# A change to a kernel

A Trainium2 kernel in raw Bass. Each change is traced through the code before it is run; then its result is given, and at the end why.

## The inputs

From the reference program:

~~~python
D_MODEL = 1024
BATCH = 1
SEQ = 512
DEPTH = 2
HG_HEADS = 4
HG_DIM = 128
HG_WIDTH = HG_HEADS * HG_DIM
HG_CHUNK = 64
NSA_HEADS = 8
NSA_KV_HEADS = 2
NSA_GROUP = NSA_HEADS // NSA_KV_HEADS
NSA_DIM = 64
NSA_WIDTH = NSA_HEADS * NSA_DIM
NSA_KV_WIDTH = NSA_KV_HEADS * NSA_DIM
CMP_LEN = 32
CMP_STRIDE = 16
CMP_HIDDEN = 256
SLC_LEN = 64
SLC_TOP = 16
SLC_QBLOCK = 32
WINDOW = 512
SWA_QBLOCK = 128
N_BRANCH = 3
MIX_WIDTH = HG_WIDTH + NSA_WIDTH
D_FF = ((8 * D_MODEL + 3 * 256 - 1) // (3 * 256)) * 256
ROPE_THETA = 10000.0
RMS_EPS = 1e-6
NEG = -1e30
FORCED_SCORE = 1e9
IN_SPLITS = (HG_WIDTH, HG_WIDTH, HG_WIDTH, HG_WIDTH, NSA_WIDTH,
             NSA_KV_WIDTH, NSA_KV_WIDTH, NSA_KV_WIDTH, NSA_KV_WIDTH, NSA_KV_WIDTH, NSA_KV_WIDTH,
             NSA_HEADS * N_BRANCH)
IN_WIDTH = sum(IN_SPLITS)
IN_SPLIT_POINTS = tuple(int(v) for v in np.cumsum(IN_SPLITS)[:-1])
DEPTH_2 = 1
HEAD_DIM = 64
FOX_HEADS = 8
FOX_WIDTH = FOX_HEADS * HEAD_DIM
DIFF_HEADS = 4
def setup_inputs(seed=0):
    out = dict(first_inputs(seed))
    for name, value in second_inputs(seed + 1).items():
        if name != "x":
            out[name + "_2"] = value
    return out
def setup_inputs(seed=0):
    import zlib
    import numpy as np
    out = dict(_drawn_inputs(seed))
    spreads = {}
    factors = {'hg_lb_logits': 5.621,
     'q_gain': 4.261,
     'k_gain': 4.115,
     'cmp_pe_k': 3.168,
     'g_mix_2': 3.455,
     'b_fgate_2': 4.58,
     'lambda_q2_2': 3.255,
     'lambda_k2_2': 8.0,
     'g_diff_sub_2': 7.875,
     'g_cross_2': 8.0,
     'g_mem_2': 8.0,
     'g_ffn_2': 2.915,
     'b_group_2': 8.0,
     'b_expert_2': 8.0,
     'g_final_2': 2.757}
    for name, (base, spread) in spreads.items():
        noise = np.random.default_rng([zlib.crc32(name.encode()), seed]).standard_normal(out[name].shape)
        drawn = base * np.exp(spread * noise) if base else spread * noise
        out[name] = __import__('jax').numpy.asarray(drawn.astype(out[name].dtype))
    for name, factor in factors.items():
        out[name] = (out[name] * factor).astype(out[name].dtype)
    return out
~~~

## The kernel

This version passes the check below. Parts that the changes do not touch are left out, as marked.

~~~python
from contextlib import ExitStack
import numpy as np
import concourse.bass as bass
from concourse import mybir
F32 = mybir.dt.float32
F32R = mybir.dt.float32r
BF16 = mybir.dt.bfloat16
I32 = mybir.dt.int32
ALU = mybir.AluOpType
ACT = mybir.ActivationFunctionType
AX = mybir.AxisListType
P = 128
# ... lines 13 to 18 left out
CMP_N = (T - 32) // 16 + 1
# ... lines 20 to 33 left out
T_WO = 34
T_FFI = 42
T_FFO = 86
T_LAYER = 108
B_FQ, B_FK, B_FV, B_DQ, B_DK, B_DV, B_GA, B_CK, B_CV = 0, 4, 8, 12, 16, 20, 24, 40, 42
B_AB, B_WO, B_CQ, B_CO, B_TILES = 44, 52, 60, 62, 64
NTILES = DEPTH * T_LAYER + B_TILES
# ... lines 41 to 46 stand in the diff
OVB = OVER + 1
NBLK = NEXP + OVB + 2
EMPTY = 8192.0
K_ONES, K_BEFORE, K_TID = (2 + QT) * P, (3 + QT) * P, (4 + QT) * P
K_GRAM = K_TID + 8
TWO_PI = 2 * np.pi
ROPES = 7
EV = dict(
# ... lines 55 to 61 left out
    f=4, ln=4, kd=4, kqexp=4, ediff=4, eexp=4, e=4, gram=16, at=16, qk=4,
# ... lines 63 to 74 left out
def build(nc, ring_w, xT_in, cols_in, misc_in, tabs_in, masks_in, par_in, sel_in, pos_in, memT_in, gfin_in,
          w_gate, w_up, w_down, hm_dram, y_dram, out):
    ctx = ExitStack()
    with ctx:
        def sb(name, shape, dt=F32):
            return ctx.enter_context(nc.sbuf_tensor(name, shape, dt))
        PS = ctx.enter_context(nc.psum_tensor("PS", [P, 8, 512], F32))
        xT = sb("xT", [P, KO, T])
# ... lines 83 to 86 left out
        xraw = sb("xraw", [P, 2 * KO * T])
# ... lines 88 to 90 left out
        ring = sb("ring", [P, RING, 1024])
        whi, = aliased(F32R, ("whi", [P, 2, 1024]))
        whi_f = sb("whi_f", [P, 2, 1024])
        wsm = sb("wsm", [P, 2, 7 * 24 + P], F32R)
        cols = sb("cols", [P, DEPTH, NCOL])
        lcol = sb("lcol", [P, NCOL])
        misc_all = sb("misc_all", [P, DEPTH, MISC])
        misc = sb("misc", [P, MISC])
# ... lines 99 to 105 stand in the diff
        lnb = sb("lnb", [P, T])
        cos, sin = tabs[:, 0:T], tabs[:, T:2 * T]
        ones_d, ones_h, ones_64, rotm, ident = (mats[:, i * P:i * P + P] for i in range(5))
        valid0 = mats[:, 5 * P:5 * P + 1]
        ident_b = maskb[:, 0:P]
        causal_b = maskb[:, P:2 * P]
        arena_r, = aliased(F32R, ("arena_r", [P, ARENA]))
        arena = sb("arena", [P, ARENA])
        def at_(off, *shape):
            n = int(np.prod(shape))
            assert off + n <= ARENA, (off, n)
            v = arena[:, off:off + n]
            if len(shape) == 2:
                v = v.rearrange("p (a b) -> p a b", b=shape[1])
            elif len(shape) == 3:
                v = v.rearrange("p (a b c) -> p a b c", b=shape[1], c=shape[2])
            elif len(shape) == 4:
                v = v.rearrange("p (a b c d) -> p a b c d", b=shape[1], c=shape[2], d=shape[3])
            return v
        kT = at_(3584, 4, T)
        qT = at_(5632, 4, T)
        mixT = at_(3584, 8, T)
# ... lines 128 to 134 stand in the diff
        VC = at_(19968, 2, 4, 64)
        E = at_(0, LEVELS, T)
        craw = at_(18944, 2, T)
        keT = at_(7680, 3, 4, P)
        Sst = at_(7680 + 1536, 4, P)
        qst = [[arena_r[:, 1024 * j + T * g:1024 * j + T * g + T] if j < 3 else xl[:, g, :] for g in range(2)]
# ... lines 141 to 147 left out
        act = at_(0, FFC, T)
        sqe = at_(0, KO, T)
        sq8 = at_(12288, KO, T)
        fq, fk, fv = at_(0, 4, T), at_(2048, 4, T), at_(4096, 4, T)
        dq, dk, dv = at_(6144, 4, T), at_(8192, 4, T), at_(10240, 4, T)
        sga = at_(12288, 16, T)
        msq = at_(16384, KO, MEM)
# ... lines 155 to 157 left out
        yg = [at_(1024 * i, D) for i in range(2 * QT)]
# ... lines 159 to 163 left out
        turned = PS[:, 0:2, :].rearrange("p c (a b) -> p (c a) b", b=P)
        sil, hid_tok = xn[TB:P, 2, :], xn[TB:P, 3, :]
        hT = [xn[:, 4, 4 * TB * u:4 * TB * u + 4 * TB].rearrange("p (a b) -> p a b", b=TB) for u in range(2)]
        memn = sb("memn", [P, KO, MEM])
        ftmp = sb("ftmp", [P, 2, T])
        ekb_r, = aliased(F32R, ("ekb_r", [P, 4, T]))
# ... lines 170 to 176 stand in the diff
        qgn = sb("qgn", [P, 4, T])
        first_down = (whi_f[:, :, :].rearrange("p a b -> p (a b)"), qgn[:, :, :].rearrange("p a b -> p (a b)"))
        qg, qnb = qgn[:, 0:2, :], qgn[:, 2:4, :]
        rrs = sb("rrs", [P, 2, T])
        rstd = rrs[:, 0, :]
        hsb = (rrs[:, 0, :], rrs[:, 1, :])
        Pr8 = (ftmp[:, 0, :], ftmp[:, 1, :], rrs[:, 1, :], qgn[:, 1, :], qgn[:, 3, :], rrs[:, 0, :], lnb, qgn[:, 0, :])
        PT4 = (sq2[:, 0, :], sq2[:, 1, :], gtmp[:, 0:T], gtmp[:, T:2 * T])
# ... lines 185 to 189 left out
        hid = sb("hid", [P, 2, 2, 62])
        kcr = sb("kcr", [P, 32])
        nmx = sb("nmx", [P, 4, 4])
        Lt = sb("Lt", [P, 2, 24])
        Rc = sb("Rc", [P, 24])
        gates = sb("gates", [P, QT, 24])
        lb = sb("lb", [P, DEPTH, 4])
        lbl = sb("lbl", [P, 8])
        lnl = sq2[:, 0, 0:P].rearrange("p (a b) -> p a b", b=64)
        sems = {k: ctx.enter_context(nc.semaphore(k)) for k in EV}
# ... lines 200 to 208 left out
        v_ch = ctx.enter_context(nc.semaphore("v_ch"))
# ... lines 210 to 212 left out
        sel = gtmp[:, :].rearrange("p (a b) -> p a b", b=P)
# ... lines 214 to 216 left out
        small = sb("small", [P, 16])
        cqT = gtmp[:, :].rearrange("p (a b) -> p a b", b=T)
# ... lines 219 to 226 left out
        pos = sb("pos", [P, 2, QT])
        wts = sb("wts", [P, 2, QT])
        slot8 = sb("slot8", [P, 3, 2 * QT])
        idxi = sb("idxi", [P, 2], I32)
        idyi = sb("idyi", [P, 2], I32)
# ... lines 232 to 234 left out
        ovi = sb("ovi", [P, 24], I32)
# ... lines 236 to 242 left out
        MS = {k: ctx.enter_context(nc.semaphore("m_" + k)) for k in (
# ... lines 244 to 246 left out
            "gm", "useD")}
        MS.update({k: [ctx.enter_context(nc.semaphore(f"m_{k}{u}")) for u in range(n)]
                   for k, n in (("xg", 2), ("wG", 4), ("wU", 4), ("wD", 4), ("wS", 2), ("yd", 2), ("yg", QT))})
        def lin(i, u, mult=1, c=0):
# ... lines 251 to 255 left out
        def blocks(eng, body, first, end):
            body(first // 2, 0, False, True)
            body(first // 2, 1, True, True)
            with eng.Fori(first // 2 + 1, end // 2 - 1) as i:
# ... lines 260 to 265 left out
        def nth(name, l, n):
            return l * EV[name] + (n + CREDIT.get(name, 0))
        NSA_BANKS = (0, 1, 7)
        NSA_QT = 18
        def nsa_items():
            items = []
            for qt in range(QT):
                q = slice(qt * P, qt * P + P)
                n = P * (qt + 1)
                bank = 5 + (qt + 1) % 2
                for br in range(2):
                    for h in (0, 4, 1, 5, 2, 6, 3, 7):
# ... lines 278 to 282 left out
                        items.append(dict(kind="full", qt=qt, n=n, sc=sc, nb=qt + 1, pv=pv, gate=3 * h + 1 + br))
                    if br:
                        continue
                    for g in range(2):
                        half = slice(64 * g, 64 * g + 64)
                        sc = [(0, P, ident_b, maskb[:, 2 * P + qt * P:3 * P + qt * P])]
                        for j in range(4):
                            sc.append((32 * j, 32 * j + CMP_N, qr[half, j, q], kcr[half, 0:CMP_N]))
                        pv = [(PS[64 * g:64 * g + 64, bank, P * j:P * j + P], VC[:, g, j, :], 0) for j in range(4)]
                        items.append(dict(kind="cmp", qt=qt, n=P, sc=sc, nb=1, pv=pv, g=g))
            full = cmp = 0
            for k, it in enumerate(items):
# ... lines 295 to 301 left out
        def block2_pairs():
            pairs, turn, scaled = [], 0, 0
            for qt in range(QT):
                qs, n = slice(qt * P, qt * P + P), P * (qt + 1)
                for j in range(8):
                    i, fox, its = j % 4, j >= 4, []
                    for c in range(2):
                        half = slice(64 * c, 64 * c + 64)
                        qq, kk = (fq, fk) if fox else (dq, dk)
                        sc = [(0, n, qq[half, i, qs], kk[half, i, 0:n])]
                        if fox:
                            sc.append((0, n, sel_r[:, 2 * i + c, :], negc_r[:, 0:n]))
                        its.append(dict(k=2 * len(pairs) + c, sc=sc + [(n - P, n, ident_b, causal_b)]))
                    nt = 2 if fox else 1
                    pairs.append(dict(m=len(pairs), qt=qt, n=n, nb=qt + 1, fox=fox, i=i, its=its, turns=range(turn, turn + nt),
# ... lines 317 to 320 left out
        def cross_pairs(m0, turn, scaled):
            pairs = []
            for m in range(8):
                qt, i = m // 2, m % 2
                its = []
                for c in range(2):
                    half = slice(64 * c, 64 * c + 64)
                    its.append(dict(k=2 * (m0 + m) + c, sc=[(0, MEM, cqT[half, i, qt * P:qt * P + P], ckT[half, i, :])]))
                pairs.append(dict(m=m0 + m, qt=qt, n=MEM, nb=2, fox=True, i=i, its=its,
# ... lines 330 to 357 left out
        done = slice(0, (QT - 1) * P)
        y_mix = [(fq if j < 4 else dq)[:, j % 4, done] for j in range(8)]
        last_q = slice((QT - 1) * P, QT * P)
        block = ctx.enter_context(nc.Block())
        @block.sync
        def _(sp):
# ... lines 364 to 368 left out
            def load_tiles(first, end):
                with sp.Fori(first // RING, end // RING) as i:
# ... lines 371 to 376 left out
            sp.dma_start(maskb[:, :].bitcast(mybir.dt.uint16), masks_in).then_inc(s_tab, 16)
            load_tiles(RING, PARAMS2_AT)
            sp.dma_start(par[:, 0:M_END], par_in).then_inc(sems["b_in"], 16)
            sp.dma_start(gtmp[:, 0:T].bitcast(I32), pos_in).then_inc(sems["b_in"], 16)
# ... lines 381 to 383 left out
            def load(w, i, u, e, h, free=False):
                if not free:
                    sp.wait_ge(MS["useD" if w == "D" else "gm"], lin(i, u, 2, h - 3))
                half = slice(2048 * h, 2048 * h + 2048)
# ... lines 388 to 435 left out
        def _(pool):
            def split(base, t, second=None):
                pool.wait_ge(slot[t % RING], base * (16 // RING) + 16 * (t // RING + 1))
                hi = whi[:, t % 2, :] if second is None else second
                if second is None:
# ... lines 441 to 452 left out
            def decayed(l, h, half):
# ... lines 454 to 456 left out
                for j in range(LEVELS)[4 * half:4 * half + 4]:
                    w = 64 >> j
                    e = E[:, j, :].rearrange("p (n two w) -> p n two w", two=2, w=w)
                    kv = kT[:, h, :].rearrange("p (n two w) -> p n two w", two=2, w=w)
                    qv = qT[:, h, :].rearrange("p (n two w) -> p n two w", two=2, w=w)
# ... lines 462 to 465 left out
            with pool.Fori(0, DEPTH) as l:
                base = l * T_LAYER
                for t in range(T_FFI):
                    for j, at in enumerate(DECAYED_AT):
                        if at == t:
# ... lines 471 to 543 left out
        def _(act_e):
# ... lines 545 to 593 left out
            def evac(l, t):
# ... lines 595 to 598 left out
                if t < 4:
                    ins = nc.scalar.activation(kT[:, t, :], src, ACT.Sigmoid)
                elif t < 8:
                    ins = nc.scalar.activation(qT[:, t - 4, :], src, ACT.Silu)
# ... lines 603 to 609 left out
            def step(l, kind, i):
# ... lines 611 to 628 left out
                elif kind == "decay":
                    ln_exp_tables()
                    act_e.wait_ge(sems["ediff"], nth("ediff", l, i + 1))
                    nc.scalar.activation(E[:, :, :], E[:, :, :], ACT.Exp).then_inc(sems["eexp"], 1)
                elif kind == "hi" and i == 3:
                    act_e.wait_ge(sems["tile"], nth("tile", l, T_HI + 4))
                    for st in range(4):
                        nc.scalar.activation(Vh[:, st, :], PS[:, 2 + st, :], ACT.Identity).then_inc(sems["vh"], 1)
# ... lines 637 to 664 left out
                elif kind == "qs":
                    act_e.wait_ge(sems["rope"], nth("rope", l, i + 1))
                    if i < 3:
                        act_e.wait_ge(sems["gram"], nth("gram", l, 16))
                    else:
                        act_e.wait_ge(sems["tile"], nth("tile", l, T_V + 2))
                    for g in range(2):
                        own = slice(64 * g, 64 * g + 64)
                        ins = nc.scalar.activation(qst[i][g][own, :], qr[own, i, :], ACT.Identity)
                    ins.then_inc(sems["qh"], 1)
                elif kind == "ks":
                    act_e.wait_ge(sems["rope"], nth("rope", l, 4 + i + 1))
                    act_e.wait_ge(sems["tile"], nth("tile", l, T_V + 2))
                    for g in range(2):
                        own = slice(64 * g, 64 * g + 64)
                        for rows in (own, slice(64 - 64 * g, 128 - 64 * g)):
                            ins = nc.scalar.activation(kst[i][g][0][rows, :], kr[own, i, :], ACT.Identity)
# ... lines 682 to 935 left out
            def xgt_a(i, u):
                act_e.wait_ge(MS["xt"], lin(i, u, 1, 1))
                act_e.wait_ge(MS["gm"], lin(i, u, 2, -2))
                nc.scalar.activation(xgT[u % 2], turned[:, :, 0:TB], ACT.Identity).then_inc(MS["xea"], 1)
            def silu(i, u):
                act_e.wait_ge(MS["gm"], lin(i, u, 2, 2))
# ... lines 942 to 971 left out
        def _(v):
            ch = {"base": 0, "n": 0}
            def v_step():
                ch["n"] += 1
                return ch["base"] + ch["n"]
# ... lines 977 to 988 left out
            def step(l, kind, i):
# ... lines 990 to 1009 left out
                elif kind == "gate_h":
                    v.wait_ge(sems["evac"], nth("evac", l, i + 1))
                    nc.vector.tensor_scalar(ftmp[:, i % 2, :], kT[:, i, :], lcol[:, C_LB + 4 + i:C_LB + 5 + i],
                                                  lcol[:, C_LB + i:C_LB + i + 1], ALU.mult, ALU.add).then_inc(v_ch, 1)
                    v.wait_ge(v_ch, v_step())
                    nc.vector.tensor_scalar(kT[:, i, :], ftmp[:, i % 2, :], -1.0, 1.0, ALU.mult, ALU.add
# ... lines 1016 to 1030 left out
                elif kind == "decay":
                    if i >= 1:
                        v.wait_ge(sems["gram"], nth("gram", l, 4 * i))
                    for j in range(LEVELS):
                        w = 64 >> j
                        e = E[:, j, :].rearrange("p (n two w) -> p n two w", two=2, w=w)
                        bv = bT[:, i, :].rearrange("p (n two w) -> p n two w", two=2, w=w)
                        ref = bv[:, :, 0, w - 1:w].broadcast_to([P, T // (2 * w), w])
                        nc.vector.tensor_tensor(e[:, :, 0, :], ref, bv[:, :, 0, :], ALU.subtract)
                        ins = nc.vector.tensor_tensor(e[:, :, 1, :], bv[:, :, 1, :], ref, ALU.subtract)
                    ins.then_inc(sems["ediff"], 1)
                elif kind == "gram":
# ... lines 1043 to 1053 stand in the diff
                    v.wait_ge(sems["kqexp"], nth("kqexp", l, i + 1))
                    v.wait_ge(sems["e"], nth("e", l, i + 1))
                    v.wait_ge(sems["gram"], nth("gram", l, 4 * i + 4))
                    nc.vector.tensor_copy(ebl[:, i, :],
                                          ebuf[:, i % 2, :].rearrange("p (c t) -> p c t", t=P)[:, :, P - 1])
                    nc.vector.tensor_tensor(qT[:, i, :], qT[:, i, :], ebuf[:, i % 2, :], ALU.mult)
                    nc.vector.tensor_tensor(kT[:, i, :], kT[:, i, :], kdb[:, i % 2, :], ALU.mult
                                            ).then_inc(sems["qk"], 1)
# ... lines 1062 to 1068 left out
                elif kind == "rr":
# ... lines 1070 to 1076 left out
                    nc.vector.tensor_tensor(gtmp[:, 0:n], src, sn, ALU.mult)
                    nc.vector.tensor_tensor(gtmp[:, T:T + n], qnb[:, i % 2, 0:n], cs, ALU.mult).then_inc(v_ch, 1)
                    v.wait_ge(v_ch, v_step())
                    nc.vector.tensor_tensor(dst, gtmp[:, 0:n], gtmp[:, T:T + n], ALU.add).then_inc(sems["rope"], 1)
# ... lines 1081 to 1092 left out
                elif kind == "cmpo":
                    v.wait_ge(sems["vc"], nth("vc", l, 1))
                    for j in range(4):
                        rows = slice(32 * j, 32 * j + CMP_N)
                        ins = nc.vector.tensor_copy(VC[rows, :, j, :],
                                                    PS[rows, 6, P:2 * P].rearrange("p (g d) -> p g d", d=64))
                    ins.then_inc(sems["vcc"], 1)
                elif kind == "ql":
                    v.wait_ge(sems["qh"], nth("qh", l, i + 1))
                    for g in range(2):
                        own, other = slice(64 * g, 64 * g + 64), slice(64 - 64 * g, 128 - 64 * g)
                        ins = nc.vector.tensor_tensor(qst[i][g][other, :], qr[own, i, :], qst[i][g][own, :], ALU.subtract)
                    ins.then_inc(sems["ql"], 1)
                elif kind == "kl":
                    v.wait_ge(sems["kh"], nth("kh", l, i + 1))
                    for g in range(2):
                        own = slice(64 * g, 64 * g + 64)
                        for rows in (own, slice(64 - 64 * g, 128 - 64 * g)):
                            ins = nc.vector.tensor_tensor(kst[i][g][1][rows, :], kr[own, i, :], kst[i][g][0][own, :],
# ... lines 1112 to 1117 left out
                elif kind == "state":
                    if i < 3:
# ... lines 1120 to 1122 left out
                        for h in range(4):
                            d = PS[:, 5, P * h:P * h + P]
                            if i == 0:
                                ins = nc.vector.tensor_copy(Sst[:, h, :], d)
                            else:
                                ins = nc.vector.scalar_tensor_tensor(out=Sst[:, h, :], in0=Sst[:, h, :],
# ... lines 1129 to 1144 left out
                elif kind == "ffn":
                    def hidden_pair(j):
                        v.wait_ge(sems["rstd"], nth("rstd", l, 2))
                        for u in range(2):
# ... lines 1149 to 1152 left out
                            nc.vector.tensor_tensor(gtmp[:, T * u:T * u + T], PS[:, 2 * u + 1, :], rstd, ALU.mult
# ... lines 1154 to 1156 left out
                            nc.vector.tensor_tensor(act[:, j * 2 + u, :], sq2[:, u, :], gtmp[:, T * u:T * u + T],
# ... lines 1158 to 1177 left out
            def step2(kind, i):
# ... lines 1179 to 1190 left out
                elif kind == "angles":
                    ang, kf = gtmp[:, 0:T], gtmp[:, T:2 * T]
# ... lines 1193 to 1222 left out
                elif kind == "lam":
# ... lines 1224 to 1227 left out
                    nc.vector.tensor_reduce(small[:, 0:2], lnl[:, :, :], AX.X, ALU.add).then_inc(sems["dve_once"], 1)
# ... lines 1229 to 1253 left out
                elif kind == "rr":
# ... lines 1255 to 1258 left out
                    nc.vector.tensor_tensor(gtmp[:, 0:T], PS[:, 7, :], sin, ALU.mult)
                    nc.vector.tensor_tensor(gtmp[:, T:2 * T], qnb[:, i % 2, :], cos, ALU.mult).then_inc(v_ch, 1)
                    v.wait_ge(v_ch, v_step())
                    nc.vector.tensor_tensor(dst, gtmp[:, 0:T], gtmp[:, T:2 * T], ALU.add).then_inc(sems["rope"], 1)
# ... lines 1263 to 1267 left out
                elif kind == "merge":
                    for c in range(8):
# ... lines 1270 to 1274 left out
                        nc.vector.tensor_tensor(gtmp[:, 0:T], sga[:, c, :], PS[:, b, :], ALU.mult)
                        nc.vector.tensor_tensor(gtmp[:, T:2 * T], sga[:, 8 + c, :], PS[:, b + 1, :], ALU.mult
                                        ).then_inc(v_ch, 1)
                        v.wait_ge(v_ch, v_step())
                        nc.vector.tensor_tensor(merged[:, c, :], gtmp[:, 0:T], gtmp[:, T:2 * T], ALU.add
# ... lines 1280 to 1326 left out
            def cmp_scaled(l, it):
# ... lines 1328 to 1331 left out
                nc.vector.tensor_reduce(tot, pr, AX.X, ALU.add).then_inc(v_ch, 1)
# ... lines 1333 to 1343 left out
            def attend_nsa(l):
                for s in range(len(NSA) + NSA_V + 2):
                    it = item_at(NSA, s)
                    if it:
                        k, n = it["k"], it["n"]
                        v.wait_ge(sems["sc"], nth("sc", l, k + 1))
                        if it["kind"] == "cmp":
# ... lines 1351 to 1353 left out
                            nc.vector.tensor_reduce(nmx[:, k % 4, :], scores, AX.X, ALU.max).then_inc(v_ch, 1)
# ... lines 1355 to 1359 left out
                        else:
                            nc.vector.tensor_reduce(nmx[:, k % 4, 0:1], PS[:, NSA_BANKS[k % 3], 0:n], AX.X, ALU.max,
# ... lines 1362 to 1394 left out
                    if qt is not None:
                        v.wait_ge(sems["yh"], nth("yh", l, qt + 1))
                        cols = slice(qt * P, qt * P + P)
                        nc.vector.tensor_tensor(otl[:, :, cols], PS[:, 5 + (qt + 1) % 2, :].rearrange(
                            "p (j t) -> p j t", t=P), oth[:, :, cols], ALU.subtract).then_inc(sems["ofree"], 1)
            def maxes(l, pr, bank_of):
                for it in pr["its"]:
                    k = it["k"]
                    v.wait_ge(sems["sc"], nth("sc", l, k + 1))
                    nc.vector.tensor_reduce(nmx[:, k % 4, 0:1], PS[:, bank_of(k), 0:pr["n"]], AX.X, ALU.max, negate=True
# ... lines 1405 to 1460 left out
            def attend_cross(l):
                for m in range(len(CROSS) + B2_V):
# ... lines 1463 to 1471 left out
                    if m >= 4 and m % 2 == 0:
                        qt = m // 2 - 2
                        qs = slice(qt * P, qt * P + P)
# ... lines 1475 to 1508 left out
            assert ch["n"] == V_FIRST, ch["n"]
            v.wait_ge(s_in, 16)
            with v.Fori(0, DEPTH) as l:
                ch["n"] = 0
                ch["base"] = l * V_CH + V_FIRST
                for kind, i in DVE_STEPS:
                    step(l, kind, i)
                assert ch["n"] == V_CH, ch["n"]
            ch["n"] = 0
            ch["base"] = DEPTH * V_CH + V_FIRST
# ... lines 1519 to 1527 left out
            gm, gs, prm, v1, v2, dd = (rt[:, 16 + 4 * j:20 + 4 * j] for j in (0, 2, 3, 4, 5, 1))
# ... lines 1529 to 1538 left out
            red(gm, g4, AX.X, ALU.max).then_inc(v_ch, 1)
            v.wait_ge(v_ch, v_step())
            ge = rt[:, 0:16].rearrange("p (q g) -> p q g", g=4)
            tt(ge, g4, gm.unsqueeze(2).broadcast_to([P, 4, 4]), ALU.subtract).then_inc(MS["rq"], 1)
# ... lines 1543 to 1546 left out
            tt(pri, g4, gm.unsqueeze(2).broadcast_to([P, 4, 4]), ALU.is_equal).then_inc(v_ch, 1)
# ... lines 1548 to 1550 left out
            red(prm, pri, AX.X, ALU.max).then_inc(v_ch, 1)
# ... lines 1552 to 1565 left out
            def first_best(vmax, oh):
                red(vmax, em[:, :, :], AX.X, ALU.max).then_inc(v_ch, 1)
# ... lines 1568 to 1572 left out
                red(prm, tmpe[:, :, :], AX.X, ALU.max).then_inc(v_ch, 1)
# ... lines 1574 to 1589 left out
            more = gtmp[:, 0:7 * NEXP].rearrange("p (e j) -> p e j", j=7)
# ... lines 1591 to 1593 left out
            red(ovc, more, AX.X, ALU.add).then_inc(v_ch, 1)
# ... lines 1595 to 1615 left out
            for k, oh in enumerate((oh1, oh2)):
                tt(tmpe[:, :, :], rnk[:, :, :], oh[:, :, :], ALU.mult).then_inc(v_ch, 1)
                v.wait_ge(v_ch, v_step())
                red(pos[:, k, :], tmpe[:, :, :], AX.X, ALU.add).then_inc(v_ch, 1)
# ... lines 1620 to 1628 left out
            red(blkno, reach[:, :, 1:], AX.X, ALU.add).then_inc(v_ch, 1)
# ... lines 1630 to 1657 left out
            j8 = gtmp[:, 0:512].rearrange("p (j e) -> p j e", e=NEXP)
            j8b = gtmp[:, 512:1024].rearrange("p (j e) -> p j e", e=NEXP)
# ... lines 1660 to 1670 left out
            red(small[:, 0:16], j8, AX.X, ALU.add).then_inc(v_ch, 1)
# ... lines 1672 to 1676 left out
            red(gs, ge, AX.X, ALU.add).then_inc(v_ch, 1)
# ... lines 1678 to 1732 left out
        def _(pe):
            mm = nc.tensor.matmul
            def mm3(out, a, b, start, stop, skip_group_check=False):
                mm(out, a[0], b[0], start=start, stop=False, skip_group_check=skip_group_check)
                mm(out, a[0], b[1], start=False, stop=False, skip_group_check=skip_group_check)
                return mm(out, a[1], b[0], start=False, stop=stop, skip_group_check=skip_group_check)
            def weights(t, cols):
                return whi[:, t % 2, cols], wlo[:, t % RING, cols]
            def feature_major(l, out, t, wait, wait_low=None):
                if wait is None:
                    for c in range(KO):
                        ins = mm3(out, weights(t, slice(c * P, c * P + P)), (xh[:, c, :], xl[:, c, :]),
                                  start=(c == 0), stop=(c == 7))
                    return ins
                for c in range(KO):
                    pe.wait_ge(sems["xh"], nth("xh", l, wait + c + 1))
                    for w in weights(t, slice(c * P, c * P + P)):
# ... lines 1750 to 1754 left out
            def step(l, kind, i):
# ... lines 1756 to 1760 left out
                elif kind == "hi":
                    if i == 0:
                        pe.wait_ge(sems["at"], nth("at", l, 16))
                    pe.wait_ge(sems["split"], nth("split", l, T_HI + i + 1))
                    for k in range(2):
                        ko = 2 * i + k
                        for st in range(4):
                            ins = mm3(PS[:, 2 + st, :], [x[:, ko, st * P:st * P + P] for x in (xh, xl)],
                                      weights(T_HI + i, slice(k * T, k * T + T)), start=(ko == 0), stop=(ko == 7))
                    ins.then_inc(sems["tile"], 1)
                elif kind == "v":
# ... lines 1772 to 1774 left out
                    for k in range(4):
                        ko = 4 * i + k
                        for st in range(4):
                            a = [x[:, ko, st * P:st * P + P] for x in (xh, xl)]
                            b = weights(T_V + i, slice(k * 256, k * 256 + 256))
                            for j, (x, w) in enumerate(((a[0], b[0]), (a[0], b[1]), (a[1], b[0]))):
                                ins = mm(PS[:, 2 + st // 2, 256 * (st % 2):256 * (st % 2) + 256], x, w,
                                         start=(ko == 0 and j == 0 and st % 2 == 0), stop=(ko == 7 and j == 2),
                                         skip_group_check=True)
                    ins.then_inc(sems["tile"], 1)
                elif kind == "gram":
# ... lines 1786 to 1800 stand in the diff
                        pe.wait_ge(sems["evac"], nth("evac", l, 12 + i + 1))
                    else:
                        pe.wait_ge(sems["kce"], nth("kce", l, 1))
                    pe.wait_ge(sems["rrstd"], nth("rrstd", l, i))
                    dst = PS[:, 6, 0:n] if i < 6 else PS[:, 5, 256:256 + n]
                    mm(dst, ones_64, sq2[:, i % 2, 0:n], start=True, stop=True).then_inc(sems["stat"], 1)
                elif kind == "rr":
# ... lines 1808 to 1823 left out
                elif kind == "cmpt":
# ... lines 1825 to 1832 left out
                    for pr in range(4 * q, 4 * q + 4):
# ... lines 1834 to 1836 left out
                        for hc in range(2):
                            of = 2 * CMP_N * hc
                            w = (pr % 4) * 256 + hc * P
                            ins = mm(PS[:, 1 - kv, of:of + 2 * CMP_N], ring[:, (T_CMP + i) % RING, w:w + P],
                                     rhs, start=(pr == 0 and hc == 0), stop=(pr == 15), skip_group_check=True)
# ... lines 1842 to 1859 left out
                elif kind == "ket":
# ... lines 1861 to 1865 left out
                    for h in range(4):
                        ins = nc.tensor.transpose(PS[:, 5 - i % 2, h * P:h * P + P], kT[:, h, i * P:i * P + P], ident)
                    ins.then_inc(sems["ket"], 1)
                elif kind == "state":
# ... lines 1870 to 1874 left out
                        pe.wait_ge(sems["s"], nth("s", l, i))
                    if i >= 2:
                        pe.wait_ge(sems["oc"], nth("oc", l, i - 1))
                    if i < 3:
                        pe.wait_ge(sems["kec"], nth("kec", l, i + 1))
                        for h in range(4):
                            ins = mm(PS[:, 5, h * P:h * P + P], keT[:, i, h, :], Vh[:, i, h * P:h * P + P],
                                     start=True, stop=True)
# ... lines 1883 to 1891 stand in the diff
                    if i == 0:
                        pe.wait_ge(sems["vn"], nth("vn", l, 2))
                    if i >= 2:
                        pe.wait_ge(sems["hrs"], nth("hrs", l, i - 1))
                    mm(PS[:, 2 + i % 2, :], ones_h, sq2[:, i % 2, :], start=True, stop=True).then_inc(sems["hst"], 1)
                elif kind == "attention":
                    pe.wait_ge(s_tab, 32)
# ... lines 1899 to 1939 left out
            def step2(kind, i):
# ... lines 1941 to 1961 left out
                elif kind == "tok":
# ... lines 1963 to 1965 left out
                    for q in range(nt):
                        pe.wait_ge(sems["split"], nth("split", l, t0 + q + 1))
                        for k in range(2):
                            ko = 2 * q + k
                            for st in range(4):
                                toks, of = slice(st * P, st * P + P), slice(k * T, k * T + T)
# ... lines 1972 to 1985 left out
                elif kind == "merge":
                    pe.wait_ge(sems["yl"], 10)
                    for c in range(8):
# ... lines 1989 to 1994 left out
                        for k in range(8):
                            ins = mm3(PS[:, b + k // 4, :], weights(B_AB + c, slice(k * P, k * P + P)),
# ... lines 1997 to 2018 left out
            def kouter_pair(l, t, k, first, second, buf=None, streamed=True):
                buf = k % 2 if buf is None else buf
                halves = ((whi[:, t % 2, :], t, buf), (second, t + 1, 1 - buf))
                for j, c in PAIR:
# ... lines 2023 to 2027 left out
                    of = slice(c * P, c * P + P)
                    ins = mm3(PS[:, c, :], (hi[:, of], wlo[:, w % RING, of]), (xs[:, b, 0, :], xs[:, b, 1, :]),
                              start=first and j == 0, stop=j == 1)
# ... lines 2031 to 2034 left out
            def kouter(l, wait_t, t, k, first, last, chunks=range(8), buf=None):
# ... lines 2036 to 2039 left out
                for c in chunks:
                    ins = mm3(PS[:, c, :], weights(t, slice(c * P, c * P + P)), (xs[:, buf, 0, :], xs[:, buf, 1, :]),
                              start=first, stop=bool(last))
# ... lines 2043 to 2047 left out
            def scores(l, pr, bank_of, nb):
# ... lines 2049 to 2051 left out
                for it in its:
                    lo, hi, lhsT, rhs = it["sc"][0]
                    ins = mm(PS[:, bank_of(it["k"]), lo:hi], lhsT, rhs, start=True, stop=(len(it["sc"]) == 1),
                             skip_group_check=True)
                    if len(it["sc"]) == 1:
                        ins.then_inc(sems["sc"], 1)
                for it in its:
                    for j, (lo, hi, lhsT, rhs) in enumerate(it["sc"][1:]):
                        ins = mm(PS[:, bank_of(it["k"]), lo:hi], lhsT, rhs, start=False, stop=(j == len(it["sc"]) - 2),
                                 skip_group_check=True)
                        if j == len(it["sc"]) - 2:
                            ins.then_inc(sems["sc"], 1)
            def nsa_scores(l, it):
# ... lines 2065 to 2073 left out
                for j, (lo, hi, lhsT, rhs) in enumerate(it["sc"]):
                    ins = mm(PS[:, NSA_BANKS[k % 3], lo:hi], lhsT, rhs, start=(j == 0), stop=(j == len(it["sc"]) - 1),
                             skip_group_check=True)
# ... lines 2077 to 2088 left out
            def pv_pair(l, one, two):
                pe.wait_ge(sems["pt"], nth("pt", l, two["k"] + 1))
                qt, first = one["qt"], one["k"] % NSA_QT == 0
                if one["k"] == 0:
                    pe.wait_ge(sems["vcc"], nth("vcc", l, 1))
                if first and qt >= 2:
                    pe.wait_ge(sems["ofree"], nth("ofree", l, qt - 1))
                n = len(one["pv"])
                for i in range(n):
                    for it in (one, two):
                        o, w, b = it["pv"][i]
                        ins = mm(o, w, PT4[it["k"] % 4][:, b * P:b * P + P], start=first and i == 0,
                                 stop=it["k"] % NSA_QT >= NSA_QT - 2 and i == n - 1, skip_group_check=True)
# ... lines 2102 to 2124 left out
            def mix_part(l, c, j):
# ... lines 2126 to 2129 left out
                ins = mm3(PS[:, c, :], weights(t, slice(of, of + P)), (oth[:, j, :], otl[:, j, :]),
                          start=(j == 0 and c < 6), stop=(j == 3), skip_group_check=True)
                if j == 3:
                    ins.then_inc(sems["tile" if c % 2 else "res"], 1)
            def turn_rows(l, pr, Pr):
                if not pr["fox"]:
                    pe.wait_ge(sems["mixtok"], nth("mixtok", l, 4 * pr["qt"] + pr["i"] + 1))
                for j, t in enumerate(pr["turns"]):
# ... lines 2138 to 2145 left out
            def products(l, pr, values, bank, PT):
                i, nb = pr["i"], pr["nb"]
                pe.wait_ge(sems["pt"], nth("pt", l, pr["turns"][-1] + 1))
                for kb in range(nb):
                    for j, t in enumerate(pr["turns"]):
# ... lines 2151 to 2155 left out
                        ins = mm(o, w, PT[t % 4][:, kb * P:kb * P + P], start=(i == 0 and kb == 0), stop=(kb == nb - 1),
                                 skip_group_check=True)
# ... lines 2158 to 2221 left out
            def out_part(l, c, k, bank):
# ... lines 2223 to 2230 left out
                ins = mm3(PS[:, bank, :], weights(t, slice(of, of + P)), (woh[k], wol[k]), start=(k == 0),
                          stop=(k == 3 and c < 6), skip_group_check=True)
                if k == 3:
                    ins.then_inc(sems["tile" if c % 2 else "wpart"], 1)
            def gate_part(l, n):
# ... lines 2236 to 2240 left out
                for c in (2 * q, 2 * q + 1):
                    ins = mm3(PS[:, 2, :], weights(t, slice(c * P, c * P + P)), (xh[:, c, :], xl[:, c, :]),
# ... lines 2243 to 2253 left out
            ones_b, before_b = maskb[:, K_ONES:K_ONES + P], maskb[:, K_BEFORE:K_BEFORE + P]
# ... lines 2255 to 2262 left out
            for qt in range(QT):
                for j, half in enumerate((lnb, ftmp[:, 0, :])):
# ... lines 2265 to 2300 left out
            def gate_up(i, u):
                pe.wait_ge(MS["xea"], lin(i, u, 1, 1))
                pe.wait_ge(MS["hm"], lin(i, u, 1, 0))
                for h in range(2):
                    pe.wait_ge(MS["wG"][2 * (u % 2) + h], (i + u // 2) * 16 + 16)
                    pe.wait_ge(MS["wU"][2 * (u % 2) + h], (i + u // 2) * 16 + 16)
                    for c in range(4 * h, 4 * h + 4):
                        of = slice(T * c, T * c + T)
# ... lines 2309 to 2311 left out
                    ins.then_inc(MS["gm"], 1)
# ... lines 2313 to 2319 left out
            def down(i, u, quarters=range(4), bank=5):
# ... lines 2321 to 2324 left out
                first = isinstance(i, int) and i == u == 0
                for k in quarters:
                    if first:
# ... lines 2328 to 2330 left out
                    w = first_down[k // 2][:, 1024 * (k % 2):1024 * (k % 2) + 1024] if first else (
# ... lines 2332 to 2381 left out
    + [("trig", 0), ("feat", 7), ("flog", 0), ("tok", 0)]
    + [("feat", 8), ("msq", 0), ("feat", 9), ("rr", 0), ("feat", 10), ("rr", 1), ("feat", 11), ("norm", 1), ("rr", 2)]
    + [x for i in range(12, 16) for x in (("feat", i), ("rr", i - 9))] + [("tok", 1), ("rr", 7)]
    + [("attention", 0), ("merge", 0), ("kouter", 0), ("norm", 2), ("feat", 34), ("feat", 35), ("cross", 0),
       ("kouter", 1), ("norm", 3)])
PAIR = [(0, 0), (0, 1)] + [x for c in range(2, 8) for x in ((0, c), (1, c - 2))] + [(1, 6), (1, 7)]
PARAMS2_AT = 204
DECAYED_AT = [7, 9, 13, 13, 17, 17, 20, 20]
A_CH = 2 + ROPES + 4
V_FIRST = 4
V_CH = 110 + V_FIRST
def lhs_tile(w):
    return w.reshape(KO, P, -1).transpose(1, 0, 2)
def ring_tiles(a):
    out = np.zeros((NTILES, P, 1024), np.float32)
    for l in range(DEPTH):
        w, base = a["w_in"][l], l * T_LAYER
        hq, hf, hi, hg, nq, kc, vc, ks, vs, kw, vw = (w[:, o:o + n] for o, n in (
            (0, 512), (512, 512), (1024, 512), (1536, 512), (2048, 512), (2560, 128), (2688, 128), (2816, 128),
            (2944, 128), (3072, 128), (3200, 128)))
        for i in range(4):
# ... lines 2403 to 2412 left out
        for j, x in enumerate((a["cmp_w1_k"][l], a["cmp_w1_v"][l])):
# ... lines 2414 to 2444 left out
def block2_params(a):
# ... lines 2446 to 2453 left out
    for j, name in enumerate(("lambda_q1_2", "lambda_k1_2", "lambda_q2_2", "lambda_k2_2")):
# ... lines 2455 to 2463 left out
def layer_columns(a):
    out = np.zeros((P, DEPTH, NCOL), np.float32)
    for l in range(DEPTH):
# ... lines 2467 to 2470 left out
        for j, br in enumerate((1, 2, 0)):
            out[:, l, C_KG + (j + 1) % 3] = np.tile(a["k_gain"][l][br], 2)
        for j, pe in enumerate((a["cmp_pe_k"][l], a["cmp_pe_v"][l])):
# ... lines 2474 to 2487 left out
def constants():
# ... lines 2489 to 2495 left out
        if m % 64 < 32:
            rot[m + 32, m] = -1.0
        else:
            rot[m - 32, m] = 1.0
    valid = np.zeros((P, P))
    valid[31:, 0] = 1.0
# ... lines 2502 to 2511 stand in the diff
    for qt in range(QT):
        n = np.arange(P) % 32
        ok = (n[None, :] < CMP_N) & (n[None, :] * 16 + 31 <= tok[qt][:, None])
        masks.append(np.where(ok, 0.0, NEG))
    masks += [np.ones((P, P)), s < t]
    tid = np.zeros((P, 8))
    tid[:, 0] = p
    tid[:, 1:1 + QT] = np.arange(QT) * P
    masks += [tid] + gm
# ... lines 2521 to 2552 left out
~~~

## The check

Each version is built for the chip and then run in the instruction-level simulator with its race detector on. The run must end, and the outputs must be finite and agree with the reference within bounds. A version can fail by a data race, a semaphore race, a deadlock, NaN or inf, wrong values, a read of memory that it has not written, or a refusal by the build. The simulator fills memory that was never written with NaN and refuses most reads of bytes that still belong to an earlier tile.

## Change 1, to the kernel above

~~~diff
--- before.py
+++ after.py
@@ -41,6 +41,7 @@
 C_MIX, C_FFN, C_GN, C_QG, C_KG, C_PE, C_LB, NCOL = 0, 8, 16, 17, 18, 21, 85, 93
 ARENA = 20480
 LEVELS = 7
+GRAM = LEVELS * 64
 MISC = 8 * 24 + 2 * 2 * 64
 M_MIX, M_MEM, M_CROSS, M_FFN, M_SUB, M_FREQ, M_BF, M_WF, M_LAM, M_WGE, M_BGE, M_IOTA, M_E, M_P, M_Q, M_END = (
     0, 8, 16, 24, 32, 33, 34, 35, 99, 355, 643, 679, 807, 839, 840, 848)
@@ -99,7 +100,7 @@
         tabs_r, = aliased(F32R, ("tabs_r", [P, 2 * T]))
         tabs = sb("tabs", [P, 2 * T])
         mats = sb("mats", [P, 5 * P + 1])
-        maskb = sb("maskb", [P, K_GRAM + 8 * P], BF16)
+        maskb = sb("maskb", [P, K_GRAM + GRAM], BF16)
         eps = sb("eps", [P, 4])
         grp = eps[:, 2:4]
         sq2 = sb("sq2", [P, 2, T])
@@ -128,7 +129,8 @@
         bT = at_(7680, 4, T)
         sgT = at_(9728, 4, T)
         Vh = at_(11776, 4, T)
-        AT = at_(13824, 16, P)
+        AT = at_(13824, 16, 64)
+        AT0 = at_(13824 + 1024, 16, 64)
         qr = at_(15872, 4, T)
         kr = at_(17920, 2, T)
         Vn = at_(18944, 4, 256)
@@ -170,7 +172,7 @@
         ekb = sb("ekb", [P, 4, T])
         ebuf, kdb = ekb[:, 0:2, :], ekb[:, 2:4, :]
         ebl = sb("ebl", [P, 4, 4])
-        gmask = maskb[:, K_GRAM:K_GRAM + 8 * P]
+        gmask = maskb[:, K_GRAM:K_GRAM + GRAM]
         one = sb("one", [P, 1])
         gtmp = sb("gtmp", [P, 8 * P])
         xs, = aliased(F32R, ("xs", [P, 2, 2, T]))
@@ -1043,11 +1045,11 @@
                     if i == 0:
                         v.wait_ge(s_tab, 32)
                     v.wait_ge(sems["gram"], nth("gram", l, i + 1))
-                    b = 2 + 2 * (i % 2)
-                    nc.vector.tensor_tensor(gtmp[:, :], PS[:, b:b + 2, :].rearrange("p a b -> p (a b)"),
-                                            gmask, ALU.mult).then_inc(v_ch, 1)
+                    b = 2 + i % 4
+                    nc.vector.tensor_tensor(gtmp[:, 0:GRAM], PS[:, b, 0:GRAM], gmask, ALU.mult).then_inc(v_ch, 1)
+                    nc.vector.tensor_copy(AT0[0:64, i, :], PS[0:64, b, GRAM:GRAM + 64])
                     v.wait_ge(v_ch, v_step())
-                    nc.vector.tensor_reduce(AT[:, i, :], gtmp[:, :].rearrange("p (l t) -> p t l", t=P),
+                    nc.vector.tensor_reduce(AT[:, i, :], gtmp[:, 0:GRAM].rearrange("p (l t) -> p t l", t=64),
                                             AX.X, ALU.add).then_inc(sems["at"], 1)
                     v.wait_ge(sems["at"], nth("at", l, i + 1))
                 elif kind == "qk":
@@ -1786,15 +1788,16 @@
                     h, c = i // 4, i % 4
                     if c == 0:
                         pe.wait_ge(sems["e"], nth("e", l, h + 1))
-                    if i >= 2:
-                        pe.wait_ge(sems["at"], nth("at", l, i - 1))
-                    b = 2 + 2 * (i % 2)
-                    t = slice(c * P, c * P + P)
+                    if i >= 4:
+                        pe.wait_ge(sems["at"], nth("at", l, i - 3))
+                    b = 2 + i % 4
+                    first, second = (slice(c * P + 64 * hb, c * P + 64 * hb + 64) for hb in range(2))
+                    mm(PS[0:64, b, GRAM:GRAM + 64], E[:, 0, first], E[:, 0, second], start=True, stop=True)
                     for j in range(LEVELS):
-                        mm(PS[:, b + j // 4, (j % 4) * P:(j % 4) * P + P], E[:, j, t], E[:, j, t],
-                           start=True, stop=True)
-                    mm(PS[:, b + 1, 3 * P:4 * P], kT[:, h, t], qT[:, h, t], start=True, stop=True
-                       ).then_inc(sems["gram"], 1)
+                        for hb, t in enumerate((first, second)):
+                            a, x = (E[:, j + 1, t], E[:, j + 1, t]) if j < LEVELS - 1 else (kT[:, h, t], qT[:, h, t])
+                            ins = mm(PS[64 * hb:64 * hb + 64, b, 64 * j:64 * j + 64], a, x, start=True, stop=True)
+                    ins.then_inc(sems["gram"], 1)
                 elif kind == "rs":
                     n = T if i < 6 else CMP_N
                     if i < 6:
@@ -1883,9 +1886,14 @@
                         ins.then_inc(sems["ds"], 1)
                     for h in range(4):
                         o = PS[:, 6 + i % 2, h * P:h * P + P]
-                        ins = mm(o, Vh[:, i, h * P:h * P + P], AT[:, 4 * h + i, :], start=True, stop=(i == 0))
+                        for rows in (slice(0, 64), slice(64, P)):
+                            mm(o[:, rows], Vh[rows, i, h * P:h * P + P], AT[rows, 4 * h + i, :], start=True, stop=False,
+                               skip_group_check=True)
+                        ins = mm(o[:, 64:P], Vh[0:64, i, h * P:h * P + P], AT0[0:64, 4 * h + i, :], start=False,
+                                 stop=(i == 0), skip_group_check=True)
                         if i:
-                            ins = mm(o, Sst[:, h, :], qT[:, h, i * P:i * P + P], start=False, stop=True)
+                            ins = mm(o, Sst[:, h, :], qT[:, h, i * P:i * P + P], start=False, stop=True,
+                                     skip_group_check=True)
                     ins.then_inc(sems["osum"], 1)
                 elif kind == "hn":
                     pe.wait_ge(sems["hsq"], nth("hsq", l, i + 1))
@@ -2502,10 +2510,11 @@
     mats = [np.full((P, P), 1.0 / D), np.full((P, P), 1.0 / P), ones_64, rot, np.eye(P), valid]
     s, t = p[:, None], p[None, :]
     gm = []
-    for j in range(LEVELS):
+    s64, t64 = s % 64, t[:, 0:64]
+    for j in range(1, LEVELS):
         w = 64 >> j
-        gm.append((s // (2 * w) == t // (2 * w)) & (s // w % 2 == 0) & (t // w % 2 == 1))
-    gm.append(s == t)
+        gm.append((s64 // (2 * w) == t64 // (2 * w)) & (s64 // w % 2 == 0) & (t64 // w % 2 == 1))
+    gm.append(s64 == t64)
     tabs = np.concatenate([np.cos(ang), np.sin(ang)] + mats, 1).astype(np.float32)
     tok = np.arange(T).reshape(QT, P)
     masks = [np.eye(P), np.where(t > s, NEG, 0.0)]
~~~

### Trace

1. The hunks, in order.
 - `GRAM = LEVELS * 64` is a new constant, 448.
 - `maskb` becomes `K_GRAM + GRAM` wide, 576 bf16 columns narrower.
 - `AT` becomes `[16, 64]` at 13824, and the new `AT0` has the same shape at 14848.
 - `gmask` is resized to 448 columns.
 - DVE `gram`: bank `2 + i % 4`, a 448-column multiply, a new copy into `AT0`, and a reduce into 64 columns.
 - PE `gram`: the wait on `at` goes from `i - 1` to `i - 3`, with one bank per item and 64-wide products.
 - PE `state`: banks 6 and 7, where one product per head becomes three, plus the `Sst` product.
 - Host masks: levels 1 to 6 and the diagonal, 64 columns each.

2. Space and the arena. `AT` covers 13824..14847 and `AT0` covers 14848..15871. `qr` starts at 15872, so the two fill exactly the old 16*128 words. `maskb` shrinks. No room is missing.

3. Masks. `range(1, LEVELS)` gives 6 arrays plus `s64 == t64`, so 7 arrays of [128, 64] = 448 columns. `gmask` is `K_GRAM` to `K_GRAM + 448`, with `[tid] + gm` last in the list, so each block j sits at 64*j. PE puts level j+1 at block j for j = 0..5 and the `kT`/`qT` product at block 6, where the diagonal mask lies. For level 1, w = 32 and a 2w block is 64 tokens, so nothing at levels 1..6 crosses the halves. Level 0 (w = 64) pairs s in the first half with t in the second, which is exactly `E[:, 0, first]` against `E[:, 0, second]`. The decomposition is the old one.

4. Gram banks. Items i = 0, 1, 2, 3 use banks 2, 3, 4, 5, and i = 4 takes bank 2 again. It waits for `nth("at", l, 1)`, the reduce of item 0; i = 15 takes bank 5 and waits for a count of 12, so items 0..11 are reduced and item 11, the bank's last user, is free. Could the new `tensor_copy` from `PS[0:64, b, GRAM:GRAM + 64]` still be reading then? It is issued before the reduce that increments `at`, and the Trainium skill's PSUM page calls the VectorE queue strict FIFO; its data has a reader only behind that same increment. DVE waits `gram` count i + 1 before either PSUM read, and the increment sits on the last of the 15 products, which complete in program order. The next item writes another bank. This place closes.

5. Gram product shapes and bits. For hb = 0 and 1 the outputs are partitions 0..63 and 64..127, columns 64j to 64j+63, all K = 128. Each has start and stop, and none is accumulated onto afterwards, so bits cleared by a later start matter to nobody: data stays. Columns 448..511 on partitions 0..63 are written first and read only there. Every byte of the 448-column multiply is written on both halves. The multiply takes one PSUM input and one SBUF input, which is legal.

6. The v_ch count. One increment stays on the multiply and one `v_step()` follows; the copy increments nothing. `V_CH = 110 + V_FIRST` is still met. The reduce views `gtmp[:, 0:448]` as (l t) with t = 64, giving [P, 64, 7] reduced over l into `AT[:, i, :]`. Shapes agree.

7. `AT0` before its reads. All 16 items write `AT0[0:64, i, :]`; `state` reads `AT0[0:64, 4 * h + i, :]` only. PE `hi` at i = 0 waits for `at` 16, and the reduce behind that count follows each copy. No unwritten byte is read.

8. `state`, shapes. For rows 0..63: `Vh[0:64, i, 128 columns]` against `AT[0:64, .., 64]` gives [128, 64] into `o[:, 0:64]`. For rows 64..127 it goes into `o[:, 64:128]`. `AT0` adds rows 0..63 into `o[:, 64:128]`. As arithmetic, this is the old triangular product. The open question is which bits stand when each product lands.

9. Bits at i = 0, h = 0, bank 6. First product: start, clears the bank's bits on all four quadrants, writes columns 0..63 and sets their bits. Second product: `start=True` again, columns 64..127. The Trainium skill's PSUM page says a starting matmul clears bits over the whole 2 KiB bank on the quadrants written, and not just over its own columns. Thus the bits of columns 0..63 become clear, data intact; those of 64..127 are set. The `AT0` product with `start=False` finds set bits and adds correctly. At i = 0 there is no `Sst` product, so columns 0..63 are read as written. Chunk 0 is right. h = 1..3 clear bits again, but each head's earlier columns are finished.

10. Bits at i = 1, h = 0, bank 7. After the same three products, columns 0..63 hold the intra-chunk sum with clear bits, and columns 64..127 hold the sum with set bits. Then `mm(o, Sst[:, h, :], qT[...], start=False, ...)` covers all 128 columns. On 64..127 it adds. On 0..63 the bits are clear, so it overwrites: the sum `Vh` x `AT` for those 64 tokens is lost, and only the inter-chunk state term is left. Does any line set these bits again between? The only product between is the `AT0` one, on `o[:, 64:P]`. Nothing does.

11. Remaining trips. i = 2 (bank 6) and i = 3 (bank 7) repeat this for h = 0..3, in both layers: tokens 128..191, 256..319 and 384..447 lose their local part, including the diagonal kT·qT term. The old code had a single start per head over all 128 columns before `Sst`, so its bits were set. Other places here respect the rule, for instance `start=(ko == 0 and j == 0 and st % 2 == 0)` in `v`, which starts a shared bank once. `skip_group_check=True` on the products means a group check does not stand in the way.

12. Row tiles. The first two products use K = 64 at rows 0..63 and 64..127 and write one bank. The Trainium skill warns that TensorE writes from different row tiles into one bank and quadrant can collide on silicon. Whether the simulator's detector reports two writes of one in-order queue is not shown. This is a possible B, ranked lower.

13. Weighing. Steps 2 to 7 close. Step 10 is certain on every schedule: finite but incomplete sums for half the tokens of three chunks, in every head. The values feed the mix path and later layers, so an error of that size is expected past the bounds. Row-tile collision is only possible. The forecast is wrong values.

Verdict before the run: it gives wrong values (chance of passing: 4 in 100).

### Result

The version failed with a data race.

~~~text
PsumBankConflict: PSUM bank conflict (core 0): PE WRITE(PS) and the earlier PE WRITE(PS) both use PSUM bank 6, partitions 0-31, and nothing orders them: the earlier instruction is PE instruction #968 and engine PE is only synchronized with PE instructions through #963. PSUM collision: two Tensor Engine matmuls from different row tiles (stationary operands at SBUF partitions 0 and 64, tiling mode 64x128) write the same PSUM bank quadrant (partitions 0-127 and 0-127) without ordering. The PE array runs different row tiles of one tiling mode concurrently; on trn2 this is NRT error 1004 (PSUM_COLLISION) at 4 or more fp32 columns per matmul and silently wrong sums at 1-2 columns.
Prior Instruction I-8158 :  PE Matmult out=[dt.float32@PS_set+3072:[[4096, 128], [1, 64]]] in=[dt.float32@arena_set+13824:[[20480, 64], [1, 64]], dt.float32@arena_set+11776:[[20480, 64], [1, 128]]] start_tensor_calc=True stop_tensor_calc=False tile_size=(64, 128) tile_position=(0, 0) 
Current Instruction I-8159 :  PE Matmult out=[dt.float32@PS_set+3136:[[4096, 128], [1, 64]]] in=[dt.float32@arena_set+1324544:[[20480, 64], [1, 64]], dt.float32@arena_set+1322496:[[20480, 64], [1, 128]]] start_tensor_calc=True stop_tensor_calc=False tile_size=(64, 128) tile_position=(64, 0) 
~~~

## Trying a fix

Step 12 ranked this fault lower: #968 is the rows-64 product into bank 6, unordered after the rows-0 product from partition 0. Step 10's cleared bits stand in the same lines. A repair needs no row-64 tile and one start per head; a K = 128 second product supplies both.

~~~diff
--- before.py
+++ after.py
@@ -1050,6 +1050,9 @@
                     nc.vector.tensor_copy(AT0[0:64, i, :], PS[0:64, b, GRAM:GRAM + 64])
                     v.wait_ge(v_ch, v_step())
-                    nc.vector.tensor_reduce(AT[:, i, :], gtmp[:, 0:GRAM].rearrange("p (l t) -> p t l", t=64),
-                                            AX.X, ALU.add).then_inc(sems["at"], 1)
+                    for dst, rows in ((AT, slice(0, 64)), (AT0, slice(64, P))):
+                        ins = nc.vector.tensor_reduce(dst[rows, i, :],
+                                                      gtmp[rows, 0:GRAM].rearrange("p (l t) -> p t l", t=64),
+                                                      AX.X, ALU.add)
+                    ins.then_inc(sems["at"], 1)
                     v.wait_ge(sems["at"], nth("at", l, i + 1))
                 elif kind == "qk":
@@ -1887,8 +1890,7 @@
                     for h in range(4):
                         o = PS[:, 6 + i % 2, h * P:h * P + P]
-                        for rows in (slice(0, 64), slice(64, P)):
-                            mm(o[:, rows], Vh[rows, i, h * P:h * P + P], AT[rows, 4 * h + i, :], start=True, stop=False,
-                               skip_group_check=True)
-                        ins = mm(o[:, 64:P], Vh[0:64, i, h * P:h * P + P], AT0[0:64, 4 * h + i, :], start=False,
+                        mm(o[:, 0:64], Vh[0:64, i, h * P:h * P + P], AT[0:64, 4 * h + i, :], start=True,
+                           stop=(i == 0), skip_group_check=True)
+                        ins = mm(o[:, 64:P], Vh[:, i, h * P:h * P + P], AT0[:, 4 * h + i, :], start=False,
                                  stop=(i == 0), skip_group_check=True)
                         if i:
~~~

Only row tile 0 and full-height products now write banks 6 and 7, a mix that the scores products already use. The one start clears the bank's bits; the second product overwrites columns 64 to 127 and sets theirs, so `Sst` adds everywhere. `AT0` is written on all 128 partitions before the last reduce raises `at`. No count or space changes. The remaining risk is a detector rule for mixed heights, or a later fault that the first one hid. Chance of passing: 86 in 100.

The patched version passed the check.

The patched version passed, which bears out the race; it was not run on a chip. It cures the fault: the second product spans all rows. No run tests the single start alone. It gives up the separate rows-64 product and adds a reduce per item. Corrections: #968 is the "earlier instruction", the rows-0 product; "A repair needs no row-64 tile" is too strict, since a wait between the two products, or a different bank for one of them, would also keep them apart; "one start per head" is not required either, since one start on the bank's first product would do, as long as no start falls between a half's product and that head's `Sst` product; "Only row tile 0" holds within `state`.

## Why change 1 failed

The PSUM page gives the deciding rule: different row tiles may not access one bank at the same time, and software must order them. Bank and quadrant decide, not columns. Before the change one `Vh` x `AT` product per head over K = 128 left no row tiles to order. A chip would be harmed as well: the page measures the collision error for such writes at 4 or more fp32 columns, and these have 64.

The trace in hindsight. Step 12 had the pair and the rule, but ranked it below step 10 with "Whether the simulator's detector reports two writes of one in-order queue is not shown". The PSUM page leaves the ordering of different row tiles to software, so queue order was no protection, and the check names a race detector. Both slices, the shared bank and the missing wait were printed. The pair occurs at i = 0, h = 0, before the overwrite at i = 1 can matter, so in program order it came first. Step 13 is false for the same reason: it called the collision "only possible" and forecast wrong values, where the run stopped at the race.

Steps 9 and 10 hold by the page's bit rule, but "Chunk 0 is right" in step 9 holds for the bits only: the unordered pair already writes chunk 0. No run shows that second fault by itself. The patched version lacks it: each head starts once, on columns 0..63, and the product on `o[:, 64:P]` has `start=False`, so the bits of both halves stand when `Sst` is added.

Step 5 did not ask about row tiles for the gram products: they differ in output partitions but contract K = 128, hence no row tiles, so its finding stands.

To carry over. When a matmul's contraction is split into partition halves, check whether products whose stationary operands start at different partitions write the same PSUM bank and quadrant with no wait between; disjoint columns and PE program order do not protect them.
